# A change to a kernel

A Trainium2 kernel in raw Bass. Each change is traced through the code before it is run; then its result is given, and at the end why.

## The inputs

From the reference program:

~~~python
D_MODEL = 2048
BATCH = 1
SEQ = 512
DEPTH = 1
GRID_W = 64
ROPE_THETA = 10000.0
RMS_EPS = 1e-6
Q_BLOCK = 128
N_HEADS_A = 8
N_KV_A = 2
HEAD_DIM_A = 128
GROUPS_A = N_HEADS_A // N_KV_A
N_HEADS_B = 8
Q_LORA = 512
KV_LORA = 512
NOPE_DIM_B = 128
ROPE_DIM_B = 64
V_DIM_B = 128
QK_DIM_B = NOPE_DIM_B + ROPE_DIM_B
D_FF = ((8 * D_MODEL // 3 + 255) // 256) * 256
PLE_DIM = 256
COL_SIZES = (
    N_HEADS_A * HEAD_DIM_A,
    N_KV_A * HEAD_DIM_A,
    N_KV_A * HEAD_DIM_A,
    Q_LORA,
    KV_LORA,
    ROPE_DIM_B,
    D_MODEL,
    D_MODEL,
)
IN_COLS = sum(COL_SIZES)
SPLITS = tuple(int(s) for s in np.cumsum(COL_SIZES)[:-1])
kernel_name = "hybrid_gqa_mla_gated_encoder_block"
_drawn_inputs = setup_inputs
def setup_inputs(seed: int = 0) -> dict:
    key = jax.random.key(seed)
    ks = jax.random.split(key, 32)
    f32 = jnp.float32
    def w(k, shape, fan_in):
        return jax.random.normal(k, shape, f32) * (fan_in ** -0.5)
    def gain(k, n):
        return 1.0 + 0.02 * jax.random.normal(k, (DEPTH, n), f32)
    return {
        "x": jax.random.normal(ks[0], (BATCH, SEQ, D_MODEL), f32),
        "p": jax.random.normal(ks[1], (DEPTH, BATCH, SEQ, PLE_DIM), f32),
        "g_mix": gain(ks[2], D_MODEL),
        "w_in": w(ks[3], (DEPTH, D_MODEL, IN_COLS), D_MODEL),
        "q_norm_a": gain(ks[4], HEAD_DIM_A),
        "k_norm_a": gain(ks[5], HEAD_DIM_A),
        "q_a_norm": gain(ks[6], Q_LORA),
        "w_q_b": w(ks[7], (DEPTH, Q_LORA, N_HEADS_B * QK_DIM_B), Q_LORA),
        "kv_a_norm": gain(ks[8], KV_LORA),
        "w_kv_b": w(ks[9], (DEPTH, KV_LORA, N_HEADS_B * (NOPE_DIM_B + V_DIM_B)), KV_LORA),
        "w_a_out": w(ks[10], (DEPTH, N_HEADS_A * HEAD_DIM_A, D_MODEL), N_HEADS_A * HEAD_DIM_A),
        "w_b_out": w(ks[11], (DEPTH, N_HEADS_B * V_DIM_B, D_MODEL), N_HEADS_B * V_DIM_B),
        "w_o": w(ks[12], (DEPTH, D_MODEL, D_MODEL), D_MODEL),
        "g_ffn": gain(ks[13], D_MODEL),
        "w_gate_up": w(ks[14], (DEPTH, D_MODEL, 2 * D_FF), D_MODEL),
        "w_down": w(ks[15], (DEPTH, D_FF, D_MODEL), D_FF),
        "g_ple": gain(ks[16], D_MODEL),
        "w_ple_gate": w(ks[17], (DEPTH, D_MODEL, D_MODEL), D_MODEL),
        "w_ple_proj": w(ks[18], (DEPTH, PLE_DIM, D_MODEL), PLE_DIM),
        "g_ple_post": gain(ks[19], D_MODEL),
        "g_final": 1.0 + 0.02 * jax.random.normal(ks[20], (D_MODEL,), f32),
    }
def setup_inputs(seed=0):
    import zlib
    import numpy as np
    out = dict(_drawn_inputs(seed))
    spreads = {}
    factors = {'g_mix': 8.0,
     'q_norm_a': 8.0,
     'k_norm_a': 8.0,
     'q_a_norm': 8.0,
     'kv_a_norm': 8.0,
     'g_ffn': 4.1,
     'g_ple': 64.0,
     'g_ple_post': 55.248,
     'g_final': 8.263}
    for name, (base, spread) in spreads.items():
        noise = np.random.default_rng([zlib.crc32(name.encode()), seed]).standard_normal(out[name].shape)
        drawn = base * np.exp(spread * noise) if base else spread * noise
        out[name] = __import__('jax').numpy.asarray(drawn.astype(out[name].dtype))
    for name, factor in factors.items():
        out[name] = (out[name] * factor).astype(out[name].dtype)
    return out
~~~

## The kernel

This version passes the check below. Parts that the changes do not touch are left out, as marked.

~~~python
from contextlib import ExitStack
import numpy as np
import concourse.bass as bass
from concourse import mybir
F32 = mybir.dt.float32
F32R = mybir.dt.float32r
ALU = mybir.AluOpType
ACT = mybir.ActivationFunctionType
AX_X = mybir.AxisListType.X
P = 128
SEQ = 512
D = 2048
KD = D // P
# ... lines 14 to 20 left out
FF = D_FF // P
# ... lines 22 to 27 left out
RAW = 4
# ... lines 29 to 37 left out
N_MERGE = N_B + 32
N_WO = N_MERGE + 16
N_E = N_WO + 32
# ... lines 41 to 44 left out
G_FIRST_B = G_LAT + 5
G_B = G_FIRST_B + 1
G_MERGE = G_B + 24
G_WO = G_MERGE + 8
G_E = G_WO + 8
G_PLE = G_E + 8
G_END = G_PLE + 8
UNITS = FF + 24
LAST_UNIT = UNITS - 1
A11, A21, A22, A12 = range(4)
B11_, T1_, T4_, B21_, T2_, B22_, T3_ = range(7)
ALPHA, BETA, DELTA, GAMMA = range(4)
BANK_OF = (ALPHA, GAMMA, DELTA, BETA, ALPHA, GAMMA, ALPHA)
def pairs(v):
    return 6 if v >= FF + 16 else 8
def generation(v):
    return 0 if v < FF else 1 + (v - FF) // 8
def first_unit(g):
    return 0 if g == 0 else FF + 8 * (g - 1)
# ... lines 64 to 70 stand in the diff
GAINS = 90
OP_Q, OP_KR, OP_B = 4, 12, 13
OPS_B = 4
def build(nc, xT, pT, gains, tables, mats, w_in, w_qb, w_kvb, w_a, w_b, w_o, w_gu, w_dn, w_dn6, w_pg, w_pp,
          outT):
    with ExitStack() as ctx:
        def sb(name, shape, dt=F32):
            return ctx.enter_context(nc.sbuf_tensor(name, shape, dt))
        def sem(name):
            return ctx.enter_context(nc.semaphore(name))
        raw = sb("raw", [P, RAW, COLS // P, KP, P])
        w_hi = sb("w_hi", [P, HL, COLS // P, KP, P], F32R)
        w_lo = sb("w_lo", [P, HL, COLS // P, KP, P], F32R)
        res = sb("res", [P, KD, SEQ])
        with nc.sbuf_tensor("tmp", [P, 4, SEQ], F32) as tmp:
            pass
        raw_7 = sb("raw_7", [P, 8 * P])
        hi_2 = sb("hi_2", [P, 8 * P], F32R)
        with nc.sbuf_tensor("tab", [P, 4, SEQ], F32) as tab:
# ... lines 90 to 97 left out
        gn = sb("gn", [P, GAINS])
# ... lines 99 to 106 left out
        with nc.sbuf_tensor("arena", [P, 32, 2, SEQ], F32R) as arena:
            pass
        r0, r3, r1, r2 = (arena[:, 8 * i:8 * i + 8] for i in range(4))
        emb = sb("emb", [P, KD, SEQ])
        sb("between", [P, 20, 2, SEQ])
        x_last = sb("x_last", [P, 2, SEQ])
# ... lines 113 to 115 left out
        ps = ctx.enter_context(nc.psum_tensor("ps", [P, 8, SEQ], F32))
# ... lines 117 to 120 left out
        raw_in = [sem(f"raw_in{i}") for i in range(RAW)]
        w_hi_done, w_lo_done, piece_used = sem("w_hi_done"), sem("w_lo_done"), sem("piece_used")
        emptied = sem("emptied")
# ... lines 124 to 146 left out
        mrg_sum, mrg_hi, mrg_lo = sem("mrg_sum"), sem("mrg_hi"), sem("mrg_lo")
        s_in = [sem(f"s_in{i}") for i in range(8)]
        sum_1_in = [sem(f"sum_1_in{i}") for i in range(2)]
        s_hi, s_lo, s_used, s_sum = sem("s_hi"), sem("s_lo"), sem("s_used"), sem("s_sum")
        h_out, x_made, x_14, t_made = sem("h_out"), sem("x_made"), sem("x_14"), sem("t_made")
# ... lines 152 to 156 left out
        fill_hi, fill_lo, added = sem("fill_hi"), sem("fill_lo"), sem("added")
# ... lines 158 to 165 left out
        def u_tile(k):
            return (r0 if k < 8 else r1)[:, k % 8]
        def m_tile(k):
            return (r1 if k < 8 else r2)[:, k % 8]
# ... lines 170 to 173 left out
        def ff_pair(g):
            return (g - G_E + 2) % 4
        N_AT = [17, 18, 19, 23, 27, 31, 11, 15, 20, 21, 22, 24, 25, 26, 28, 29]
        def n_tile(k):
            return arena[:, N_AT[k]]
        K_A, V_A, Q_A = [r2[:, 0], r2[:, 1]], [r2[:, 2], r2[:, 3]], r2[:, 4]
        PT_A = [r2[:, 5], r2[:, 6], r2[:, 7]]
        Q_B, PE_B, K_B, V_B, KR_B = (r1[:, i] for i in range(5))
        PT_B = [r1[:, 5], r1[:, 6], r1[:, 7]]
# ... lines 183 to 202 left out
        RAWS = [flat(raw[:, i]) for i in range(RAW)] + [raw_45[:, 0], raw_45[:, 1], raw_6[:], raw_7[:]]
# ... lines 204 to 212 left out
        def operand(v, j):
            i = (A11, A21, A22, A12, A21, A12, A22)[j]
            return RAWS[raw_slot(v, i)][:, columns(v)]
# ... lines 216 to 245 left out
        def _(sp):
            def load(n, j, w, k0, col, cols=COLS):
                at = col * KP if isinstance(col, int) else sp.snap(col * KP)
                src = w[k0 // KP * P:(k0 // KP + 1) * P, bass.ds(at, cols * KP)]
                if not isinstance(n, int) or n >= RAW:
                    sp.wait_ge(w_lo_done, n - RAW + 1)
# ... lines 252 to 290 left out
            def gated_a_store(i, s):
                sp.wait_ge(emptied, G_MERGE if isinstance(i, int) and i == 7 else i * 3 + G_B + 5)
                sp.dma_start(gated_a.rearrange("k p s -> p k s")[:, bass.ds(i * 2, 2), :],
                             tmp[:, 2 * s:2 * s + 2, :]).then_inc(gated_a_out[s], 16)
            def head_loads(pair, odd):
                n = pair * 8 + odd * 4 + N_B - 2
                cq, ckv = at(pair * (2 * QK_B) + odd * COLS), at(pair * (2 * COLS) + odd * COLS)
                load(n, 2, w_qb, 0, cq, cols=P if odd else COLS)
                load(n + 1, 3, w_kvb, 0, ckv)
                ca = at(pair * (2 * COLS) + (odd - 1) * COLS)
# ... lines 301 to 313 left out
            with sp.Fori(2, HEADS // 2) as pair:
                for odd in range(2):
                    head_loads(pair, odd)
                    gated_a_store(pair * 2 + odd - 3, 1 - odd)
                    gate_a(pair * 2 + odd - 1, 1 - odd)
# ... lines 319 to 343 left out
                    sp.wait_ge(mrg_sum, i * 2 + s - 1)
                    merge_in(i * 2 + s, s)
            sp.wait_ge(op_lo, OP_B + OPS_B * HEADS)
            sp.dma_start(res[:, 0:8, :], x_v[:, 0:8, :]).then_inc(x_again[0], 16)
            for j in range(4):
                load(N_WO + j, j, w_o, 4 * j, 0)
            sp.wait_ge(mrg_sum, 8)
            sp.dma_start(res[:, 8:16, :], x_v[:, 8:16, :]).then_inc(x_again[1], 16)
            with sp.Fori(1, 8) as g:
                col = sp.snap(g * COLS)
                for j in range(4):
                    load(g * 4 + N_WO + j, j, w_o, 4 * j, col)
            def block_rows(v, i):
                if v < FF:
                    return w_gu[(4 * v + i) * P:(4 * v + i + 1) * P, :]
                if v < FF + 16:
                    at = (4 * (v - FF) + i) * P
                    return w_dn[at:at + P, :]
# ... lines 362 to 374 stand in the diff
                    sp.wait_ge(s_sum, 3 * (v - 2) + 1)
                elif i == A21:
                    sp.wait_ge(s_sum, 3 * (v - 2) + 3)
                elif i == A12:
                    sp.wait_ge(s_lo, 7 * (v - 2) + 6)
                else:
                    sp.wait_ge(s_lo, 7 * (v - 2) + 7)
                slot = raw_slot(v, i)
                sp.dma_start(RAWS[slot][:, columns(v)], block_rows(v, i)).then_inc(s_in[slot], 16)
            def hidden_store(m):
                sp.wait_ge(t_sum, 3 * m + 3)
                sp.dma_start(hid[m // 8, :, :, m % 8, :].rearrange("b p c -> p b c"),
                             hid_rows(2 * m).rearrange("p r (h c) -> p (r h) c", h=2)).then_inc(hid_out, 16)
            HID_BLOCK = [0, 4, 7, 2, 6, 3, 5]
            def fill(g, j):
                sp.wait_ge(hid_out, 16 * min(8 * g, FF // 2))
                if j:
                    sp.wait_ge(s_used, 7 * (first_unit(g) - 1) + j)
                elif g == 1:
                    sp.wait_ge(xs_lo, 22)
                else:
                    sp.wait_ge(s_used, 7 * first_unit(g - 1))
                n = 6 if g == 3 else 8
                sp.dma_start(x_slot(g, j)[:, 1].bitcast(F32),
                             hid[g - 1, HID_BLOCK[j], :, 0:n, :]).then_inc(fill_in[j], 16)
            def residual_again(i):
                sp.wait_ge(h_out, 16 * 8)
                sp.dma_start(res[:, 4 * i:4 * i + 4, :],
                             h_dram[4 * i:4 * i + 4].rearrange("k p s -> p k s")).then_inc(h_in[i], 16)
            for v in range(UNITS):
# ... lines 405 to 422 stand in the diff
                    residual_again(3)
                if last_before:
                    fill(last_before, 3)
                if v == FF + 1:
                    sp.wait_ge(hid_out, 16 * (FF // 2 - 1))
                    residual_again(0)
                block_load(v, A21)
                block_load(v, A22)
                if last_before:
                    for j in range(4, 7):
                        fill(last_before, j)
                if v == FF + 2:
                    sp.wait_ge(hidden, FF)
                    residual_again(2)
                if v == FF + 1:
                    sp.wait_ge(hidden, FF - 1)
                    residual_again(1)
                if v >= 4 and v % 2 == 0 and v // 2 - 2 < FF // 2:
                    hidden_store(v // 2 - 2)
                for g in (1, 2, 3):
                    if v == first_unit(g) - 1:
                        fill(g, 0)
                if v == LAST_UNIT - 5:
                    sp.wait_ge(s_used, 7 * (FF + 16))
# ... lines 447 to 453 stand in the diff
                for j in range(4):
                    load(g * 4 + N_PLE + j, j, w_pg, 4 * j, col)
            o_v = outT.rearrange("p (h k s) -> p h k s", h=2, k=KD)
            for th in range(2):
                for i, (a, b) in enumerate(OUT_TILES[th]):
                    sp.wait_ge(fin_dve, 4 * th + i + 1)
                    sp.dma_start(o_v[:, th, a:b], emb[:, a:b, HALF[th]]).then_inc(out_done, 16)
            sp.wait_ge(out_done, 16 * 9)
        @block.tensor
        def _(pe):
            mm = nc.tensor.matmul
            def product(out, hi, lo, x, start, stop, more=False):
                mm(out, hi, x[:, 0, :], start=start, stop=False, skip_group_check=more)
                mm(out, hi, x[:, 1, :], start=False, stop=False, skip_group_check=more)
                return mm(out, lo, x[:, 0, :], start=False, stop=stop, skip_group_check=more)
            def piece(n, j, bank, xs, first, last, tiles=2, before=None):
                pe.wait_ge(w_lo_done, n + 1)
                s = j % HL
                for k, x in enumerate(xs):
                    if before:
                        before(k)
                    for t in range(tiles):
                        i = product(ps[:, bank + t, :], w_hi[:, s, t, k], w_lo[:, s, t, k],
                                    x, first and k == 0, last and k == len(xs) - 1)
                i.then_inc(piece_used, 1)
            def free(g, lag=2):
                if not isinstance(g, int) or g >= lag:
                    pe.wait_ge(emptied, g - lag + 1)
# ... lines 482 to 499 left out
            def score(n, q_ops, k_ops, need, need_more=None):
# ... lines 501 to 503 left out
                pe.wait_ge(op_lo, need)
# ... lines 505 to 535 left out
            def in_group(g, after=None, tiles=2):
                free(g)
                for j in range(4):
                    def tile_ready(k, j=j):
                        pe.wait_ge(u_lo, 4 * j + k + 1)
                    piece(4 * g + j, j, 2 * (g % 2), u_pieces(j), j == 0, j == 3, tiles,
# ... lines 542 to 552 left out
            def rotary_key_group():
                free(2)
                for j in range(4):
                    pe.wait_ge(w_lo_done, N_KR + j + 1)
# ... lines 557 to 571 left out
            def gqa_head(h, kv, more):
                b = h * 8 + N_GATE
                score(h, [Q_A], [K_A[kv]], h + 5)
                free(h * 2 + G_GATE)
                piece(b, 0, 2, u_pieces(0), True, False)
                piece(b + 1, 1, 2, u_pieces(1), False, False)
# ... lines 578 to 580 left out
                piece(b + 2, 2, 2, u_pieces(2), False, False)
                piece(b + 3, 3, 2, u_pieces(3), False, True)
                turn_p(h, 0, PT_BANK)
                turn_p(h, 1, PT_BANK)
                free(h * 2 + G_GATE + 1)
                piece(b + 4, 4, 0, u_pieces(0), True, False)
# ... lines 587 to 591 left out
                piece(b + 5, 5, 0, u_pieces(1), False, False)
# ... lines 593 to 595 left out
                piece(b + 6, 6, 0, u_pieces(2), False, False)
                piece(b + 7, 7, 0, u_pieces(3), False, True)
# ... lines 598 to 603 left out
            def u_group(n, j0, group, step=None):
                free(group)
                for j in range(4):
                    piece(n + j, j0 + j, 2 * (group % 2), u_pieces(j), j == 0, j == 3)
# ... lines 608 to 612 left out
            def mla_q(h, odd):
                pe.wait_ge(emptied, h * 3 + G_B - 1)
                piece(h * 4 + N_B - 2, 2, 2, [r2[:, k] for k in range(4)], True, True, tiles=1 if odd else 2)
            def mla_kv(h):
                piece(h * 4 + N_B - 1, 3, 0, [r2[:, 4 + k] for k in range(4)], True, True)
# ... lines 618 to 622 left out
            pe.wait_ge(emptied, G_LAT + 4)
            for j in range(2):
                piece(N_LAST_GATES + 4 + j, j, 0, u_pieces(2 + j), j == 0, False)
            pe.wait_ge(emptied, G_LAT + 5)
            piece(N_FIRST_B, 2, FIRST_K_BANK, [r2[:, 4 + k] for k in range(4)], True, True)
            pe.wait_ge(rstd_done, 2)
            piece(N_FIRST_B + 1, 3, FIRST_Q_BANK, [r2[:, k] for k in range(4)], True, True)
            pe.wait_ge(v_copied, 1)
            turn_v(res[:, 3, :], FIRST_V_BANK)
            for j in range(2):
                piece(N_B + j, j, 0, u_pieces(j), False, j == 1)
            pe.wait_ge(rstd_done, 3)
            pe.wait_ge(emptied, G_B + 1)
# ... lines 636 to 639 left out
            def mla_head(pair, odd):
                h = pair * 2 + odd
# ... lines 642 to 648 left out
                pe.wait_ge(emptied, h * 3 + G_B + 3)
                piece(h * 4 + N_B + 4, 0, 2, a_rows(0), True, False)
# ... lines 651 to 654 left out
                pe.wait_ge(emptied, h * 3 + G_B + 4)
# ... lines 656 to 660 left out
                piece(h * 4 + N_B + 5, 1, 2, a_rows(1), False, True, before=last_weigh)
            mla_head(0, 0)
            mla_head(0, 1)
            with pe.Fori(1, HEADS // 2 - 1) as pair:
                mla_head(pair, 0)
                mla_head(pair, 1)
# ... lines 667 to 669 left out
            for j in range(2):
                piece(N_B + 30 + j, 2 + j, 0, a_rows(j), j == 0, j == 1)
            for kt in range(3):
                turn_p(15, kt, PT_BANK)
            pe.wait_ge(emptied, G_B + 23)
            piece(N_MERGE, 0, 2, b_rows(0), True, False)
# ... lines 676 to 679 left out
            pe.wait_ge(emptied, G_MERGE)
# ... lines 681 to 683 left out
            piece(N_MERGE + 1, 1, 0, b_rows(0), True, False, before=last_weigh)
            pe.wait_ge(o_lo, 2 * HEADS)
            for p in range(2):
                piece(N_MERGE + 2 + p, 2 + p, 2 * (1 - p), b_rows(1), False, True)
            with pe.Fori(1, 4) as i:
                for s in range(2):
                    free(i * 2 + G_MERGE + s)
                    for j in range(2):
                        piece(i * 4 + N_MERGE + 2 * s + j, 2 * s + j, 2 * (1 - s), b_rows(j), j == 0, j == 1)
            def w_o_group(g, n, s, pieces):
                free(g)
                for j in pieces:
                    pe.wait_ge(mrg_lo, 2 * j + 2)
                    piece(n + j, j, 2 * (1 - s), [m_tile(4 * j + k) for k in range(4)], j == 0, j == 3)
            with pe.Fori(0, 3) as i:
                for s in range(2):
                    w_o_group(i * 2 + G_WO + s, i * 8 + N_WO + 4 * s, s, range(4))
            w_o_group(G_WO + 6, N_WO + 24, 0, range(4))
            w_o_group(G_WO + 7, N_WO + 28, 1, range(3))
            pe.wait_ge(w_lo_done, N_WO + 32)
            hi, lo = as_4_by_256(S_HI[2]), as_4_by_256(S_LO[2])
            for k in range(4):
                for t in range(2):
                    i = product(ps[:, t, :], hi[:, t, k], lo[:, t, k], m_tile(12 + k), False, k == 3)
            i.then_inc(piece_used, 1)
            def n_group(g, n, pair):
                free(g, 4)
                for j in range(4):
                    piece(n + j, j, 2 * pair, [n_tile(4 * j + k) for k in range(4)], j == 0, j == 3)
            def down(g, n, pair0, need):
                pe.wait_ge(ff_lo, need)
                for d in range(8):
                    free(g + d, 4)
                    piece(n + d, d, 2 * ((pair0 + d) % 4), [r1[:, k] for k in range(4)], True, True)
            def strassen(v, j):
                n, w = 7 * v + j, v - FF
                if j == 0 and v == 1:
                    pe.wait_ge(emptied, G_E)
                elif j == 0 and v >= 2:
                    if w < 2:
                        pe.wait_ge(ff_sum, 2 * v - 2)
                    else:
                        pe.wait_ge(added, 5 * (w - 2) + 5)
                if j == 3 and v == 1:
                    pe.wait_ge(rstd_done, 4)
                if j >= 4:
                    if v < FF:
                        pe.wait_ge(snap, 3 * v + j - 3)
                    else:
                        pe.wait_ge(added, 5 * w + j - 3)
                g = generation(v)
                if v == 0:
                    pe.wait_ge(xs_lo, (7, 8, 14, 14, 15, 16, 17)[j])
                elif g and v == first_unit(g):
                    pe.wait_ge(fill_lo, 14 * (g - 1) + 2 * j + 2)
                pe.wait_ge(s_lo, n + 1)
# ... lines 740 to 748 left out
            for v in range(UNITS):
                for j in range(7):
                    strassen(v, j)
                    if v == 0 and j == 5:
                        pe.wait_ge(emptied, G_E)
# ... lines 754 to 756 left out
            for g in range(8):
                if g == 2:
                    pe.wait_ge(added, 5 * 24)
                if g >= 4:
                    free(G_E + g, 4)
                pe.wait_ge(w_lo_done, N_E + g // 2 + 1)
                hi, lo = (of[g // 2].rearrange("p (k c) -> p k c", k=2) for of in (E_HI, E_LO))
                for t in range(2):
                    c = 256 * (g % 2) + P * t
                    for k in range(2):
                        i = product(ps[:, 2 * ff_pair(G_E + g) + t, :], hi[:, k, c:c + P], lo[:, k, c:c + P], P_T[k],
                                    k == 0, k == 1)
                i.then_inc(piece_used if g % 2 else emb_group, 1)
            def n_group(g, n, pair):
                free(g, 4)
                for j in range(4):
                    piece(n + j, j, 2 * pair, [n_tile(4 * j + k) for k in range(4)], j == 0, j == 3)
            free(G_PLE, 4)
            for j in range(4):
                pe.wait_ge(u_lo, 26 + 4 * j + 4)
                piece(N_PLE + j, j, 2 * ff_pair(G_PLE), [n_tile(4 * j + k) for k in range(4)], j == 0, j == 3)
            pe.wait_ge(emptied, G_PLE)
            n_group(G_PLE + 1, N_PLE + 4, ff_pair(G_PLE + 1))
            total(5, 3)
            total(4, 2)
            n_group(G_PLE + 2, N_PLE + 8, ff_pair(G_PLE + 2))
            pe.wait_ge(rstd_done, 6)
            n_group(G_PLE + 3, N_PLE + 12, ff_pair(G_PLE + 3))
            for g in range(4, 7):
                n_group(G_PLE + g, N_PLE + 4 * g, ff_pair(G_PLE + g))
            def last_tile(th, t, step=None):
                for j in range(4):
                    if step and j == 3:
                        step()
                    if th == 0 and t == 0:
                        pe.wait_ge(w_lo_done, LAST + j + 1)
                    hi, lo = as_piece(LAST_HI[j]), as_piece(LAST_LO[j])
                    for k in range(4):
                        i = product(ps[:, TAIL_PAIR[th] + t, HALF[th]], hi[:, t, k],
                                    lo[:, t, k], n_tile(4 * j + k)[:, :, HALF[th]],
                                    j == 0 and k == 0, j == 3 and k == 3)
                i.then_inc(tail_tile, 1)
            def half_total(th):
                pe.wait_ge(emptied, G_PLE + 6 + th)
# ... lines 801 to 807 left out
            free(G_PLE + 7, 4)
            last_tile(0, 0)
            last_tile(0, 1)
            free(G_PLE + 8, 4)
# ... lines 812 to 815 left out
        def _(act):
            def copy(out, in_, scale=1.0):
                return nc.scalar.activation(out, in_, ACT.Copy, scale=scale)
            def whi(n, j):
                count = (n - j) * 4 + 16
                act.wait_ge(raw_in[j], count)
                if isinstance(n, int) and n >= LAST:
                    act.wait_ge(piece_used, N_E + 4)
                    copy(as_piece(LAST_HI[j]), raw[:, j]).then_inc(w_hi_done, 1)
                    return
                if isinstance(n, int) and n == N_WO + 31:
                    act.wait_ge(mrg_sum, 8)
                    copy(S_HI[2], flat(raw[:, j])).then_inc(w_hi_done, 1)
                    return
                if isinstance(n, int) and N_E <= n < N_E + 3:
                    act.wait_ge(s_used, 7 * LAST_UNIT + 5 + n - N_E)
                    copy(E_HI[n - N_E], flat(raw[:, j])).then_inc(w_hi_done, 1)
# ... lines 833 to 835 left out
                copy(w_hi[:, j % HL], raw[:, j]).then_inc(w_hi_done, 1)
            def square(s, tile, sq, need, count):
                act.wait_ge(need, count)
# ... lines 839 to 841 left out
            def sum_split(norm):
                act.wait_ge(acc_done, SQUARES[norm])
                copy(SUM_PARTS[norm][:, 0, :], sums(norm)).then_inc(sum_hi, 1)
# ... lines 845 to 852 left out
            def head_square(m, tile, need, count):
                act.wait_ge(need, count)
                nc.scalar.activation(res[:, 13:14, :], tile, ACT.Square).then_inc(hsq, 1)
                act.wait_ge(hsq, m + 1)
                copy(SQ_PARTS[:, 0:1, :], res[:, 13:14, :]).then_inc(hsq_hi, 1)
# ... lines 858 to 865 left out
            def op_split(out, in_, scale=1.0):
                copy(out[:, 0, :], in_, scale).then_inc(op_hi, 1)
# ... lines 868 to 875 left out
            def pt_split(n, kt, pt, banks=PT_BANK):
# ... lines 877 to 879 left out
                elif kt == 0 and not (isinstance(n, int) and n == 0):
                    act.wait_ge(pv_done, n * 4)
                copy(pt[kt % 3][:, 0, :], ps[:, banks[kt], :]).then_inc(pt_hi, 1)
            def o_split(n, out):
                act.wait_ge(pv_done, n * 4 + 4)
                copy(out, ps[:, 6:7, :]).then_inc(o_hi, 1)
            def ln_exp_table():
                nc.scalar.preload_act_table_set("natural_log_exp_and_others")
            act.dma_start(gn[:], gains).then_inc(gains_in, 16)
# ... lines 889 to 891 left out
            for j in range(4):
# ... lines 893 to 898 left out
                for k in range(4 * j, 4 * j + 4):
                    if k == 2:
                        act.wait_ge(x_in[0], 16)
                    copy(u_tile(k)[:, 0, :], res[:, k, :], gn[:, G_MIX + k:G_MIX + k + 1]).then_inc(u_hi, 1)
# ... lines 903 to 914 left out
            root(0, 7, 0, D)
# ... lines 916 to 920 left out
            head_square(0, res[:, 8:9, :], emptied, 3)
# ... lines 922 to 935 left out
            def gate_sigmoid(h, branch, group=None):
                t = tmp[:, 2 * branch:2 * branch + 2, :]
                act.wait_ge(emptied, (group or h * 2 + G_GATE + branch) + 1)
# ... lines 939 to 942 left out
            def latent_squares(g, first, tiles):
                for t in range(2):
                    square(first + t, tiles[:, t, :], sq_a, emptied, G_LAT + g + 1)
# ... lines 946 to 984 left out
            def latent_query(g):
                latent_squares(g, 16 + 2 * g, tmp)
                for t in range(2):
                    k = 2 * g - 4 + t
                    copy(r2[:, k, 0, :], tmp[:, t, :], gn[:, G_QA + k:G_QA + k + 1]).then_inc(u_hi, 1)
# ... lines 990 to 992 left out
            for k in range(4):
                act.wait_ge(lat_normed, k + 1)
                copy(r2[:, 4 + k, 0, :], res[:, k, :]).then_inc(u_hi, 1)
# ... lines 996 to 1008 left out
            def exps_scaled(n):
                def scaled(q):
                    act.wait_ge(rsum_done, n * 4 + q + 1)
                    copy(res[:, PROB + q, :], res[:, PROB + q, :], rrow[:, q:q + 1]).then_inc(p_done, 1)
# ... lines 1013 to 1021 left out
            def mla_q_split(h, need):
                act.wait_ge(emptied, need)
                act.wait_ge(scores, h * 4 + 4 * HEADS)
                op_split(Q_B, res[:, 0, :], SB)
            def mla_pe_split(pair, odd):
                act.wait_ge(roped, pair + 12)
                for rows in (LOWER, UPPER):
                    op_split(PE_B[rows], res[UPPER if odd else LOWER, 6, :], SB)
            def mla_k_split(n, bank=0):
                act.wait_ge(piece_used, n + 1)
                copy(K_B[:, 0, :], ps[:, bank, :]).then_inc(k_hi, 1)
            def mla_v_copy(bank=1):
                copy(res[:, 3, :], ps[:, bank, :]).then_inc(v_copied, 1)
# ... lines 1035 to 1055 left out
            def mla_head(pair, odd):
                h = pair * 2 + odd
# ... lines 1058 to 1062 left out
                mla_pe_split(pair + odd, not odd)
# ... lines 1064 to 1073 left out
            with act.Fori(0, HEADS // 2 - 1) as pair:
                mla_head(pair, 0)
                mla_head(pair, 1)
# ... lines 1077 to 1086 left out
            for p in range(8):
# ... lines 1088 to 1092 left out
                copy((r1 if p < 4 else r2)[:, 2 * p % 8:2 * p % 8 + 2, 0, :], tmp[:, 0:2, :]).then_inc(mrg_hi, 1)
            def hi(v, j):
# ... lines 1095 to 1097 left out
                elif j < 4:
                    act.wait_ge(s_in[raw_slot(v, (A11, None, A22, A12)[j])], raw_count(v))
                else:
                    act.wait_ge(s_sum, 3 * v + {4: 1, 5: 2, 6: 3}[j])
                if n < 3:
                    act.wait_ge(piece_used, N_WO + 30 + n)
                else:
                    act.wait_ge(s_used, n - 2)
                copy(S_HI[ring(n)][:, columns(v)], operand(v, j)).then_inc(s_hi, 1)
                for part in FILLS.get(n, []):
                    fill_split(*part)
            def fill_split(g, j, h):
                act.wait_ge(fill_in[j], 16 * g)
                x = fill_part(g, j, h)
                copy(x[:, 0], x[:, 1].bitcast(F32)).then_inc(fill_hi, 1)
            def x_split(j, out_k, in_, made=0, used=0):
# ... lines 1114 to 1117 left out
                copy(x_slot(0, j)[:, 0, out_k], in_).then_inc(xs_hi, 1)
            def h_store(g):
                act.wait_ge(emptied, G_WO + g + 1)
                act.dma_start(h_dram[2 * g:2 * g + 2].rearrange("k p s -> p k s"),
                              res[:, 2 * g:2 * g + 2, :]).then_inc(h_out, 16)
            def x_tiles(g):
                act.wait_ge(h_out, 16 * g + 16)
                for k in (2 * g, 2 * g + 1):
                    act.wait_ge(sq_done, 24 + k + 1)
                    copy(res[:, k, :], res[:, k, :], gn[:, G_FFN + k:G_FFN + k + 1]).then_inc(x_made, 1)
            LEFT, RIGHT = X_HALF
            SIX, TWO = slice(0, 6), slice(6, 8)
            def snap_s1(u):
# ... lines 1131 to 1135 left out
                copy(halves(ff_row(u, GS))[:, 0], ps[:, bank0(u) + ALPHA, LEFT]).then_inc(snap, 1)
            def snap_row(u):
# ... lines 1138 to 1141 left out
                copy(halves(ff_row(u, US)), ps[:, b + DELTA:b + GAMMA + 1, LEFT]).then_inc(snap, 1)
            def snap_s2(u):
                act.wait_ge(s_used, 7 * u + 5)
                copy(halves(ff_row(u, GS))[:, 1], ps[:, bank0(u) + ALPHA, LEFT]).then_inc(snap, 1)
# ... lines 1146 to 1148 left out
            def final_tile(k):
                act.wait_ge(added, 5 * (16 + k // 2) + 5)
                if k >= 8:
                    act.wait_ge(s_used, 7 * LAST_UNIT + (1 if k < 11 else 2 if k < 14 else 3))
                copy(n_tile(k)[:, 0, :], res[:, k, :], gn[:, G_PLEN + k:G_PLEN + k + 1]).then_inc(u_hi, 1)
            ln_exp_table()
            for g in range(8):
                b, e = N_WO + 4 * g, g - 1
                two = slice(2 * e, 2 * e + 2) if e < 4 else slice(2 * e - 8, 2 * e - 6)
                whi(b + 2, 2)
                if g:
                    x_tiles(e)
                whi(b + 3, 3)
                if g:
                    act.wait_ge(x_made, 2 * g)
                    x_split(B11_ if e < 4 else B21_, two, res[:, 2 * e:2 * e + 2, LEFT])
                if g < 7:
                    whi(b + 4, 0)
                else:
                    hi(0, 0)
                if 1 <= g <= 4:
                    x_split(T1_, two, res[:, 2 * e:2 * e + 2, LEFT], e + 1)
                if g < 7:
                    whi(b + 5, 1)
                if g >= 5:
                    x_split(T4_, two, res[:, 2 * e:2 * e + 2, LEFT], 3 * e - 5)
                if g == 7:
                    x_split(T2_, SIX, res[:, 0:6, LEFT], 12, N_WO + 29)
# ... lines 1177 to 1185 stand in the diff
                    hi(0, 3)
                for k in (2 * g, 2 * g + 1):
                    square(24 + k, res[:, k, :], sq_b, emptied, G_WO + g + 1)
            hi(0, 4)
            snap_s1(0)
            x_split(T2_, TWO, res[:, 6:8, LEFT], 15)
            hi(0, 5)
            snap_row(0)
            x_split(B22_, TWO, x_last[:, :, RIGHT])
            sum_split(3)
            x_split(T3_, TWO, res[:, 6:8, RIGHT], 16)
            hi(0, 6)
            for v in range(1, UNITS):
                for j in range(7):
                    hi(v, j)
                    if j == 0 and v <= FF:
                        snap_s2(v - 1)
                    if v == 1 and j == 0:
# ... lines 1204 to 1210 stand in the diff
                    if j == 5 and v < FF:
                        snap_row(v)
                    if v == FF + 18 and j in (2, 4):
                        act.wait_ge(p_in, 16)
                        copy(P_T[j // 2 - 1][:, 0, :], P_IN[:, j // 2 - 1, :]).then_inc(u_hi, 1)
                    if v in range(FF + 19, FF + 23) and j in (2, 4):
                        final_tile(2 * (v - FF - 19) + j // 2 - 1)
            def squares(first, count):
                for i in range(first, first + count):
                    k = i % 16
                    tile, need, count = ((res[:, k, :], added, 5 * (16 + k // 2) + 5) if i < 16 else
                                         (emb[:, k, :], emptied, G_E + k // 2 + 1))
                    square(40 + i, tile, sq_b, need, count)
            act.wait_ge(s_lo, 7 * UNITS)
            whi(N_E, 0)
            for k in range(8, 11):
                final_tile(k)
            whi(N_E + 1, 1)
# ... lines 1229 to 1241 left out
            def after_gate(g):
                for k in (2 * g, 2 * g + 1):
                    square(72 + k, res[:, k, :], sq_b, pg_res, g + 1)
                for k in (2 * g, 2 * g + 1):
                    copy(emb[:, k, :], res[:, k, :], gn[:, G_FIN + k:G_FIN + k + 1]).then_inc(gained, 1)
            for g in range(8):
                b = N_PLE + 4 * g
                def gate_here(i):
                    act.wait_ge(emptied, G_PLE + i + 1)
# ... lines 1251 to 1279 left out
                if g == 1:
                    root(4, 3, 2, D)
                    root(5, 2, 1, D)
# ... lines 1283 to 1298 left out
            for th in range(2):
# ... lines 1300 to 1304 left out
                for k in (14, 15):
                    copy(emb[:, k, HALF[th]], res[:, k, HALF[th]], gn[:, G_FIN + k:G_FIN + k + 1]).then_inc(gained, 1)
                root(6 + th, TAIL_SUM[th], 0, D, HALF[th])
# ... lines 1308 to 1310 left out
        def _(dve):
# ... lines 1312 to 1314 left out
            def wlo(n, j):
                dve.wait_ge(w_hi_done, n + 1)
                if isinstance(n, int) and n >= LAST:
                    dve.wait_ge(piece_used, N_E + 4)
                    tt(as_piece(LAST_LO[j]), raw[:, j], as_piece(LAST_HI[j]),
                       ALU.subtract).then_inc(w_lo_done, 1)
                    return
                if isinstance(n, int) and N_KR <= n < N_KR + 4:
                    low = w_hi[:, j % HL, 0, :, UPPER]
                    tt(low, raw[:, j, 0, :, UPPER], low, ALU.subtract).then_inc(w_lo_done, 1)
                    return
                if isinstance(n, int) and n == N_WO + 31:
                    tt(S_LO[2], flat(raw[:, j]), S_HI[2], ALU.subtract).then_inc(w_lo_done, 1)
                    return
                if isinstance(n, int) and N_E <= n < N_E + 3:
                    e = n - N_E
                    tt(E_LO[e], flat(raw[:, j]), E_HI[e], ALU.subtract).then_inc(w_lo_done, 1)
                    return
                tt(w_lo[:, j % HL], raw[:, j], w_hi[:, j % HL], ALU.subtract).then_inc(w_lo_done, 1)
# ... lines 1334 to 1338 left out
            def empty(out, bank, r, n):
                dve.wait_ge(piece_used, n + 1)
                tt(out, ps[:, bank:bank + 2, :], both(r), ALU.mult).then_inc(emptied, 1)
# ... lines 1342 to 1352 left out
            def recip(turn, norm, bank, r, width, t=slice(0, SEQ)):
                refined(rstd[:, r, t], sums(norm)[:, t], ps[:, bank, t], width, log_done, root_done, turn, refine,
                        rstd_done)
                dve.wait_ge(rstd_done, turn + 1)
# ... lines 1357 to 1359 left out
            def gain_lo(out, in_, gain, n):
                dve.wait_ge(u_hi, n + 1)
                stt(out[:, 1, :], in_, gn[:, gain:gain + 1], out[:, 0, :], ALU.mult, ALU.subtract).then_inc(u_lo, 1)
# ... lines 1363 to 1365 left out
            def head_norm(m, tile, gain):
                refined(res[:, 14, :], res[:, 13, :], ps[:, 7, :], HD, hlog, hroot, m, hrefine, hrefine)
                dve.wait_ge(hrefine, m * 4 + 4)
                stt(tile, tile, gn[:, gain:gain + 1], res[:, 14:15, :], ALU.mult, ALU.mult).then_inc(hnorm, 1)
# ... lines 1370 to 1435 left out
            recip(0, 0, 7, 0, D)
# ... lines 1437 to 1448 left out
            tt(res[:, 12, :], res[:, 12, :], res[:, 13, :], ALU.add).then_inc(emptied, 1)
# ... lines 1450 to 1452 left out
            dve.wait_ge(emptied, 4)
# ... lines 1454 to 1523 left out
            recip(1, 1, 6, 2, LORA)
            wlo(N_LAT + 11, 3)
            for k in range(4):
                r = res[:, k, :]
                stt(r, r, gn[:, G_KVA + k:G_KVA + k + 1], rstd[:, 2, :], ALU.mult, ALU.mult).then_inc(lat_normed, 1)
# ... lines 1529 to 1538 left out
            recip(2, 2, 7, 1, LORA)
# ... lines 1540 to 1545 left out
            def mla_q(h, odd):
                dve.wait_ge(op_hi, h * OPS_B + OP_B)
                dve.wait_ge(op_lo, h * OPS_B + OP_B)
                if odd:
                    dve.wait_ge(piece_used, h * 4 + N_B - 1)
                    tt(res[:, 0, :], ps[:, 2, :], rstd[:, 1, :], ALU.mult).then_inc(emptied, 1)
                else:
                    empty(res[:, 0:2, :], 2, 1, h * 4 + N_B - 2)
            def mla_rotate(pair, before):
                rotate(pair + 11, res[:, 1:2, :], 2, res[:, 6:7, :], res[:, 7:8, :], ROPE_B // 2, pair * 4 + 28, before)
# ... lines 1556 to 1563 left out
            def k_lo(h, bank=0):
                dve.wait_ge(k_hi, h + 1)
                tt(K_B[:, 1, :], ps[:, bank, :], K_B[:, 0, :], ALU.subtract).then_inc(emptied, 1)
# ... lines 1567 to 1574 left out
            dve.wait_ge(emptied, G_B + 1)
# ... lines 1576 to 1584 left out
            def gated(out, bank, gate, n):
                dve.wait_ge(piece_used, n + 1)
                tt(out, ps[:, bank:bank + 2, :], gate, ALU.mult).then_inc(emptied, 1)
            def gated_a_group(pair, s, bank, n):
                dve.wait_ge(gate_a_in[s], pair * 16 + 16)
                if isinstance(pair, int) and pair == 0:
                    dve.wait_ge(gate_out[s], 16 * HEADS)
                else:
                    dve.wait_ge(gated_a_out[s], pair * 16)
                gated(tmp[:, 2 * s:2 * s + 2, :], bank, res[:, GATE_A[s]:GATE_A[s] + 2, :], n)
            def mla_head(pair, odd):
                h = pair * 2 + odd
# ... lines 1597 to 1602 left out
                dve.wait_ge(emptied, h * 3 + G_B + 3)
                if odd:
                    mla_rotate(pair + 1, base)
# ... lines 1606 to 1615 left out
                gated_a_group(pair, odd, 2, b + 1)
# ... lines 1617 to 1619 left out
            with dve.Fori(1, HEADS // 2 - 1) as pair:
                mla_head(pair, 0)
                mla_head(pair, 1)
# ... lines 1623 to 1633 left out
            def merge_lo(p):
                out = (r1 if p < 4 else r2)[:, 2 * p % 8:2 * p % 8 + 2]
                dve.wait_ge(mrg_hi, p + 1)
# ... lines 1637 to 1653 left out
            def add_residual(d, pair, n):
                dve.wait_ge(piece_used, n + 1)
                r = res[:, 2 * d:2 * d + 2, :]
                tt(r, ps[:, 2 * pair:2 * pair + 2, :], r, ALU.add).then_inc(emptied, 1)
            def lo(v, j):
# ... lines 1659 to 1661 left out
                tt(S_LO[s][:, columns(v)], operand(v, j), S_HI[s][:, columns(v)], ALU.subtract).then_inc(s_lo, 1)
# ... lines 1663 to 1668 left out
            def a_raw(v, i):
                return RAWS[raw_slot(v, i)][:, columns(v)]
            def sum_2(v):
                dve.wait_ge(s_lo, 7 * v + 2)
                out = a_raw(v, A21)
                tt(out, out, a_raw(v, A11), ALU.subtract).then_inc(s_sum, 1)
            def sum_4(v):
                dve.wait_ge(s_lo, 7 * v + 4)
                dve.wait_ge(s_sum, 3 * v + 1)
                tt(a_raw(v, A12), a_raw(v, A12), a_raw(v, A21), ALU.subtract).then_inc(s_sum, 1)
            def sum_3(v):
                tt(a_raw(v, A22), a_raw(v, A22), a_raw(v, A21), ALU.subtract).then_inc(s_sum, 1)
# ... lines 1681 to 1688 left out
            for g in range(8):
                b, e = N_WO + 4 * g, g - 1
# ... lines 1691 to 1723 left out
            dve.wait_ge(emptied, G_E)
            nc.vector.tensor_scalar(x_last[:, 0, :], res[:, 14, :], gn[:, G_FFN + 14:G_FFN + 15], None,
                                    ALU.mult).then_inc(x_14, 1)
            dve.wait_ge(x_14, 1)
            dve.wait_ge(x_made, 15)
            t_step(res[:, 6:8, LEFT], x_last[:, :, RIGHT], res[:, 6:8, LEFT])
            dve.wait_ge(t_made, 14)
            t_step(t4_last[:, :, LEFT], x_last[:, :, LEFT], res[:, 6:8, LEFT])
            lo(0, 2)
            x_low(17, T4_, TWO, t4_last[:, :, LEFT])
            x_low(18, B21_, TWO, x_last[:, :, LEFT])
# ... lines 1735 to 1744 left out
            x_low(20, B22_, TWO, x_last[:, :, RIGHT])
            t_step(res[:, 6:8, RIGHT], x_last[:, :, RIGHT], res[:, 6:8, RIGHT])
# ... lines 1747 to 1757 left out
            def gate_scale(u):
                dve.wait_ge(ff_sum, 2 * u + 1)
                tt(ff_row(u, GG), ff_row(u, GG), rstd[:, 0, :], ALU.mult).then_inc(g_scaled, 1)
# ... lines 1761 to 1790 left out
            def add(v, need, before, rows, of):
                if 5 * (v - FF) + before > 0:
                    dve.wait_ge(added, 5 * (v - FF) + before)
                dve.wait_ge(s_used, need)
# ... lines 1795 to 1804 left out
            def add_p1(v):
                d = (v - FF) % 8
                if v < FF + 8 and d % 2 == 0:
                    dve.wait_ge(h_in[d // 2], 16)
                add(v, 7 * v + 1, -5, out_rows(v)[0][:, LEFT], ps[:, bank0(v), LEFT])
            def add_p4_p5(v):
                b = bank0(v)
                add(v, 7 * v + 3, -5, halves(out_rows(v)[1]), ps[:, b + DELTA:b + GAMMA + 1, LEFT])
            def add_u2(v):
                add(v, 7 * v + 5, -5, out_rows(v)[0][:, RIGHT], ps[:, bank0(v), LEFT])
            def final_low(k):
                gain_lo(n_tile(k), res[:, k, :], G_PLEN + k, 26 + k)
            for v in range(1, UNITS):
                lo(v, 0)
                if v <= FF:
                    gate_sum(v - 1)
                else:
                    add_c11_c12(v - 1)
                if 3 <= v <= FF + 1 and v % 2:
# ... lines 1824 to 1838 stand in the diff
                    add_p1(v)
                if v in range(FF + 19, FF + 23):
                    final_low(2 * (v - FF - 19))
                if v == FF + 18:
                    dve.wait_ge(u_hi, 25)
                    tt(P_T[0][:, 1, :], P_IN[:, 0, :], P_T[0][:, 0, :], ALU.subtract).then_inc(u_lo, 1)
                lo(v, 3)
                sum_4(v)
                if v <= FF:
                    up_scale(v - 1)
                lo(v, 4)
                sum_3(v)
                if v >= FF:
                    add_p4_p5(v)
                if v in range(FF + 19, FF + 23):
                    final_low(2 * (v - FF - 19) + 1)
                if v == FF + 18:
                    dve.wait_ge(u_hi, 26)
                    tt(P_T[1][:, 1, :], P_IN[:, 1, :], P_T[1][:, 0, :], ALU.subtract).then_inc(u_lo, 1)
# ... lines 1858 to 1877 left out
            add_c11_c12(LAST_UNIT)
            add_u3(LAST_UNIT)
# ... lines 1880 to 1886 left out
            for i in range(4):
                for e in (2 * i, 2 * i + 1):
# ... lines 1889 to 1892 left out
                    bank = 2 * ff_pair(G_E + e)
                    nc.vector.tensor_copy(emb[:, 2 * e:2 * e + 2, :],
                                          ps[:, bank:bank + 2, :]).then_inc(emptied, 1)
# ... lines 1896 to 1902 left out
            def emb_norm(g):
                for k in (2 * g, 2 * g + 1):
                    stt(emb[:, k, :], emb[:, k, :], gn[:, G_POST + k:G_POST + k + 1], rstd[:, 1, :],
                        ALU.mult, ALU.mult).then_inc(emb_normed, 1)
            for g in range(8):
# ... lines 1908 to 1933 left out
                if g == 1:
                    recip(4, 5, 3, 2, D)
                    gate_out_tile(0)
                    recip(5, 4, 2, 1, D)
# ... lines 1938 to 1967 left out
            recip(6, 6, TAIL_SUM[0], 0, D, HALF[0])
# ... lines 1969 to 1976 left out
            recip(7, 6, TAIL_SUM[1], 0, D, HALF[1])
# ... lines 1978 to 1980 left out
        def _(pool):
# ... lines 1982 to 1995 left out
            for p in range(8):
                pool.wait_ge(emptied, G_MERGE + p + 1)
# ... lines 1998 to 2003 left out
            def sum_1(v):
                into, more = raw_slot(v, A21), raw_slot(v, A22)
# ... lines 2006 to 2057 left out
def input_columns():
    heads = [h * HD + rotary_order(HD) for h in range(HEADS + KV_HEADS)]
    kr = C_KR + rotary_order(ROPE_B)
    return np.concatenate(heads + [np.arange(C_V, C_KR), kr, kr, np.arange(C_KR + ROPE_B, C_GB - ROPE_B + D)])
# ... lines 2062 to 2075 left out
def kernel(**inputs):
# ... lines 2077 to 2080 left out
    down = down_blocks(a["w_down"][0])
    given = {
# ... lines 2083 to 2090 left out
        "w_gu": gate_up_blocks(a["w_gate_up"][0]), "w_dn": down[0], "w_dn6": down[1], "w_pg": pieces(a["w_ple_gate"][0]),
# ... lines 2092 to 2100 left out
    return np.ascontiguousarray(y.reshape(SEQ, D))[None]
~~~

## The check

Each version is built for the chip and then run in the instruction-level simulator with its race detector on. The run must end, and the outputs must be finite and agree with the reference within bounds. A version can fail by a data race, a semaphore race, a deadlock, NaN or inf, wrong values, a read of memory that it has not written, or a refusal by the build. The simulator fills memory that was never written with NaN and refuses most reads of bytes that still belong to an earlier tile. The race detector takes semaphore waits and drains, with what follows from them, as order. Queue order serves between TensorE's matmuls and transposes, except in the row-tile case below; on another engine it does not order a compute instruction's write after an earlier compute instruction's read, whatever the distance. It also counts as data races, when nothing orders them, two engines on one PSUM bank and 32-partition quadrant, reads included; two matmuls from different row tiles of one tiling mode into one bank and quadrant; and two Pool instructions in which different Q7 cores both read or both write the same 16 partitions, the cores being counted from each operand's start partition. A wait on an engine's compute instruction covers its earlier compute instructions. Most reads of SBUF or PSUM bytes last written under another tensor's name are refused, padding included.

## Change 1, to the kernel above

~~~diff
--- before.py
+++ after.py
@@ -64,7 +64,7 @@
 def bank0(v):
     return 4 * ((v + 1) % 2)
 def raw_slot(v, i):
-    return (0, 1, 2, 3)[i] if v % 2 == 0 else (5, 7, 4, 6)[i]
+    return (0, 7, 5, 1)[i] if v % 2 == 0 else (2, 3, 4, 6)[i]
 def raw_count(v):
     return 16 * (v // 2 + 1)
 G_MIX, G_FFN, G_PLEN, G_POST, G_FIN, G_QA, G_KVA, G_QN, G_KN = 0, 16, 32, 48, 64, 80, 84, 88, 89
@@ -362,13 +362,14 @@
                 at = (4 * (v - FF - 16) + i) * P
                 return w_dn6[at:at + P, :]
             def block_load(v, i):
+                if v < 2 and raw_slot(v, i) < RAW:
+                    sp.wait_ge(w_lo_done, N_WO + 29 + raw_slot(v, i))
                 if v == 0:
-                    sp.wait_ge(w_lo_done, N_WO + 29 + i)
+                    if i == A21:
+                        sp.wait_ge(mrg_hi, 8)
                 elif v == 1:
                     if i == A22:
                         sp.wait_ge(acc_done, SQUARES[3])
-                    if i == A21:
-                        sp.wait_ge(mrg_hi, 8)
                     if i == A12:
                         sp.wait_ge(tot_done, 4)
                 elif i == A11:
@@ -405,18 +406,17 @@
                 last_before = {first_unit(g) + 1: g for g in (1, 2, 3)}.get(v)
                 if last_before:
                     fill(last_before, 1)
-                if v != 1:
-                    block_load(v, A11)
-                if last_before:
-                    fill(last_before, 2)
                 if v == 0:
-                    for i in (A21, A22, A12):
+                    for i in (A21, A22, A11, A12):
                         block_load(0, i)
-                    for i in (A21, A11, A22, A12):
+                    for i in (A11, A21, A22, A12):
                         block_load(1, i)
                     continue
                 if v == 1:
                     continue
+                block_load(v, A11)
+                if last_before:
+                    fill(last_before, 2)
                 block_load(v, A12)
                 if v == FF + 3:
                     sp.wait_ge(hid_out, 16 * (FF // 2))
@@ -447,7 +447,9 @@
                     sp.dma_start(P_IN, pT.rearrange("p (k s) -> p k s", s=SEQ)).then_inc(p_in, 16)
             for g in range(4):
                 src = w_pp[:, 1024 * g:1024 * g + 1024]
-                sp.wait_ge(s_lo, 7 * LAST_UNIT)
+                sp.wait_ge(s_lo, 7 * LAST_UNIT + (0 if g < 2 else 5))
+                if g >= 2:
+                    sp.wait_ge(s_sum, 3 * LAST_UNIT + 3)
                 sp.dma_start(flat(raw[:, g]), src).then_inc(raw_in[g], 16)
             with sp.Fori(0, 8) as g:
                 col = sp.snap(g * COLS)
@@ -1177,9 +1179,11 @@
                     x_split(B22_, SIX, res[:, 8:14, RIGHT], 0, N_WO + 30)
                     hi(0, 1)
                     x_split(T3_, SIX, res[:, 0:6, RIGHT], 0, N_WO + 31)
+                if g == 7:
+                    act.wait_ge(emptied, G_E)
+                    copy(x_last[:, 1, :], res[:, 15, :], gn[:, G_FFN + 15:G_FFN + 16]).then_inc(x_made, 1)
                 h_store(g)
                 if g == 7:
-                    copy(x_last[:, 1, :], res[:, 15, :], gn[:, G_FFN + 15:G_FFN + 16]).then_inc(x_made, 1)
                     hi(0, 2)
                     x_split(T4_, TWO, t4_last[:, :, LEFT], 15)
                     x_split(B21_, TWO, x_last[:, :, LEFT])
@@ -1204,7 +1208,7 @@
                         root(3, 1, 0, D)
                     if v == 1 and j == 1:
                         nc.scalar.preload_act_table(ACT.Silu)
-                    if j == 2 and v <= FF:
+                    if j == (2 if v > 1 else 3) and v <= FF:
                         gate_act(v - 1)
                     if j == 3 and v < FF:
                         snap_s1(v)
@@ -1824,15 +1828,16 @@
                     t_2(v - 2)
                 lo(v, 1)
                 sum_2(v)
-                if v == 1:
-                    recip(3, 3, 1, 0, D)
-                if v <= FF:
+                if 1 < v <= FF:
                     gate_scale(v - 1)
                 else:
                     add_u3(v - 1)
                 if 3 <= v <= FF + 1 and v % 2:
                     t_4(v - 2)
                 lo(v, 2)
+                if v == 1:
+                    recip(3, 3, 1, 0, D)
+                    gate_scale(0)
                 if v <= FF:
                     up_sum(v - 1)
                 if v >= FF:
~~~

### Trace

1. The hunks in order.
 - `raw_slot`: even units use slots 0,7,5,1 for A11,A21,A22,A12; odd units use 2,3,4,6.
 - `block_load`: the `w_lo_done` wait now goes with slots below RAW for v < 2; `mrg_hi` 8 moves to unit 0's A21.
 - SP order: unit 0 loads A21,A22,A11,A12; unit 1 loads A11,A21,A22,A12; A11 and `fill(…, 2)` move below the `continue`s.
 - `w_pp` loads: g ≥ 2 waits for `s_lo` 7·LAST_UNIT+5 and `s_sum` 3·LAST_UNIT+3.
 - ACT, g = 7: `x_last[:, 1]` is made before `h_store(7)`, after `emptied` G_E.
 - ACT: `gate_act(0)` moves from j = 2 to j = 3.
 - DVE: `recip(3…)` and `gate_scale(0)` move behind `lo(1, 2)`; the branch condition becomes `1 < v <= FF`.

2. Constants. 8·2048//3 = 5461, rounded up to a multiple of 256 gives D_FF = 5632, so FF = 44. UNITS = 68 and LAST_UNIT = 67.

3. Is the slot map consistent? Each of the eight slots appears once over the two parities, and v−2 has v's parity. `raw_count(v)` = 16·(v//2+1) gives 16 for units 0 and 1, 32 for 2 and 3, and 544 for 66 and 67. Each slot gets one load per two units, so the counts match. The recycling waits for v ≥ 2 are chosen by block index, and index and slot stay paired within a parity.

4. Are the first loads into each slot guarded? Slot 0 waits for `w_lo_done` N_WO+29, slot 1 for N_WO+30, slot 2 for N_WO+31, slot 3 for N_WO+32. Those are the subtractions of the last pieces in raw 0..3. Slot 7 had `mrg_hi` 8 under unit 1's A21 and has it now under unit 0's A21. Slot 4 (unit 1's A22) keeps `acc_done`; slot 6 (its A12) keeps `tot_done` 4. Slot 5 had no wait of its own as unit 1's A11 and has none now, but its load is earlier: it used to follow the four `w_lo_done` waits. Now, of the block loads' waits, only `mrg_hi` 8 precedes it. The last reader of raw_45's second half is in left-out lines, so this stays open.

5. Can SP block itself? Unit 1's A11 wants N_WO+31, met by the DVE without any unit-1 block. A21 wants N_WO+32, from piece N_WO+31, whose `whi(b + 3, 3)` precedes `hi(0, 0)`. A22 and A12 come after, and only lo(1,2) and later need them. No cycle shows.

6. `w_pp` into raw 0..3 at the end. Slots 0 and 1 belong to unit 66, whose seven `lo`s give s_lo = 462+7 = 469 = 7·67. Slots 2 and 3 are unit 67's A11 and A21. A11 is last read by `sum_2`, A21 by `lo(67, 4)` (s_lo 474) and then `sum_3` (s_sum 204). The new waits are exactly 469+5 and 201+3, so both buffers are free.

7. `x_last` on ACT. The copy reads `res[:, 15]` after `emptied` G_E, the same count `h_store(7)` waits for (G_WO+8 = G_E). Its single `x_made` increment remains, and the DVE still asks for 15 before using it.

8. `recip(3)` and PSUM. It reads bank 1. Unit 1 has bank0 = 0, and its only product in bank 1 is j = 3 (BETA), held by `rstd_done` 4. `lo(1, 2)` needs hi(1,2), n = 9, which needs `s_used` 7, i.e. unit 0 complete. Nothing there needs rstd. `gate_act(0)` follows hi(1,3), n = 10, `s_used` 8, the product (1,0). That product needs `emptied` G_E and s_lo 8, both earlier. No deadlock arises from the move.

9. The DVE branch by hand. It now reads `if 1 < v <= FF: gate_scale(v - 1)` with `else: add_u3(v - 1)`. For v = 2..44 the first arm runs; for v = 45..67 the second. For v = 1, `1 < 1` is false, so the else arm runs: `add_u3(0)`. Does anything exclude this? The printed `else` has no further condition. Later `if v == 1:` adds recip and `gate_scale(0)`, but does not cancel the call.

10. What does `add_u3(0)` do? Its body is left out, as is the tail of `add`. Its siblings show the pattern: `add(v, need, before, rows, of)` accumulates PSUM of unit v into `out_rows(v)`. For v = 0, 5·(0−44)+before is negative, so the `added` wait is skipped. The `s_used` need, on the siblings' pattern, is at most about 7·0+7, attainable here. So it runs rather than hangs. (0−44) % 8 = 4; `final_tile` pairs unit FF+16+k//2 with tiles k, which puts d = 4 at res tiles 8 and 9.

11. Effect on `res`. Tiles 8..11 are reloaded by `residual_again(2)` only after `hidden` FF, so they serve the gate/up phase meanwhile. Which row lies there is in left-out lines. The stray write may hit live scratch, or be erased by the reload.

12. Effect on `added`. The printed counts use five per down unit: 5·24 is the end, reached by `add_u3(LAST_UNIT)` as the last add. If `add` increments `added`, as those waits imply, the stray call leaves every later count one high. Does that matter in the loop? `strassen(v, 0)` asks 5·(w−2)+5, now met before `add_u3(v-2)`; but it also waits s_lo 7v+1, and `lo(v, 0)` follows that add on the DVE, which closes it. `strassen(v, 4)` is likewise covered by s_lo 7v+5, as `add_p1(v)` precedes `lo(v, 3)`.

13. At the end no later `lo` exists. `add_c11_c12(LAST_UNIT)` now brings `added` to 120, with `add_u3(LAST_UNIT)` still to come. PE at g = 2 does `pe.wait_ge(added, 5 * 24)` and writes pair (2+2)%4 = 0, banks 0 and 1; unit 67 has bank0 = 4·(68%2) = 0, the bank set that add reads. `final_tile(14)` and `(15)` ask 5·23+5 = 120, and read the res tiles of unit 67 while the add may be writing one. PE also waits `w_lo_done` N_E+2, whose place on the DVE is left out, so the bank pair may be closed; inside `final_tile`, ACT's reads print only `s_used` 7·67+3 besides.

14. Weighing. Slots, loads, `w_pp` and `recip` close on printed lines, slot 5 aside. The unguarded `add_u3(0)` is certain on every schedule. It touches res during unit 1 and lets the waits for the last add pass one early, so a reader or PE writer meets that add unordered. Data corruption in the feed-forward scratch giving wrong values is the second possibility. The forecast is a data race.

Verdict before the run: it fails with a data race (chance of passing: 4 in 100).

### Result

The version failed with a data race.

~~~text
PsumBankConflict: PSUM bank conflict (core 0): DVE READ(ps) and the earlier PE WRITE(ps) both use PSUM bank 4, partitions 0-31, and nothing orders them: the earlier instruction is PE instruction #12774 and engine DVE is only synchronized with PE instructions through #12731.
Prior Instruction I-13332 :  PE Matmult out=[dt.float32@ps_set+2048:[[4096, 128], [1, 256]]] in=[dt.float32r@arena_set+22016:[[32768, 128], [1, 256]], dt.float32r@hi_2_set+768:[[1024, 128], [1, 128]]] start_tensor_calc=False stop_tensor_calc=False tile_size=(128, 128) tile_position=(0, 0) 
Current Instruction I-25101 : DVE TensorTensor wait:S[s_used]>=313 out=[dt.float32@res_set+256:[[8192, 128], [1, 256]]] in=[dt.float32@ps_set+2048:[[4096, 128], [1, 256]], dt.float32@res_set+256:[[8192, 128], [1, 256]]] op=AluOpType.add  update:S[added]++1
~~~

## Trying a fix

Step 9 found the stray `add_u3(0)`, step 12 its likely extra `added`. The DVE add is `add_u2(44)`: 313 = 7·44+5, bank 4. `strassen(44, 6)`, also ALPHA, asks `added` 3, reached one add early; step 12 stopped at j = 4. The `else` must exclude v = 1.

~~~diff
--- before.py
+++ after.py
@@ -1831,5 +1831,5 @@
                 if 1 < v <= FF:
                     gate_scale(v - 1)
-                else:
+                elif v > FF:
                     add_u3(v - 1)
                 if 3 <= v <= FF + 1 and v % 2:
~~~

With `elif v > FF`, unit 1 runs neither arm, and `gate_scale(0)` still follows `recip`. The third `added` increment is then `add_u2(44)` itself, so product 6 of unit 44 cannot write bank 4 before that read. The final count of 120 again means the last add. No count or space is added. The run got past the first loads, slot 5 included; the remaining risk is the `w_pp` reuse of raw 2 and 3, whose waits add up. Chance of passing: 90 in 100.

The patched version passed the check.

The run confirms the count: without `add_u3(0)` the race at unit 44 is gone and no later fault shows; the patched version was not run on a chip. The patch cures the fault by removing a wrong call, adds no wait, and gives up neither an overlap nor any part of the change. Slot 5's early load and the `w_pp` waits passed along with the rest, untested alone. No other printed branch needs mending.

## Why change 1 failed

The deciding rule is the code's exact count on `added`: a stray increment opens a wait before the read it stands for. Before the change, v = 1 took the `if v <= FF:` arm, so no add ran before unit FF. By the Trainium skill's PSUM page, a TensorE write meeting a VectorE read in one bank and quadrant raises `PSUM_COLLISION` and gives wrong data. A chip could be harmed, since nothing orders the matmul's write after the read.

The trace in hindsight. Step 9 decided it, with step 12's insight that every later `added` count is one high.

Step 12 is false where it answers "Does that matter in the loop?" from j = 0 and j = 4 alone, since j = 6 has its own `added` wait. Step 14 inherits it: "the waits for the last add pass one early" places the meeting at the end, but the conflict is reported at unit 44.

Steps 10 and 11 rest on left-out `add` and `add_u3` bodies. The message shows the increment on `add_u2(44)`; that `add_u3` increments too follows from the printed count of five per down unit, and the passing run agrees. The scratch damage was not run separately. The end-of-run hazard of step 13 is absent from the patched version, whose count is exact. Slot 5 in step 4 drew no complaint in the passing run.

Step 5 is likely wrong that "only lo(1,2) and later need" unit 1's A22: `sum_1` takes A22's slot as `more` and A21's as `into`, and `operand` gives A21's slot to j = 1, so product j = 1 likely needs A22 as well; the body of `sum_1` is left out. Its finding that no cycle shows still stands, as the passing run ends.

To carry over. When a range condition in front of an `else` is narrowed, run every trip that it now excludes through the `else`; if the extra call increments a counting semaphore, recheck every wait on that semaphore, here each product index j, not only j = 0 and j = 4.
